# A change to a kernel

A Trainium2 kernel in raw Bass. Each change is traced through the code before it is run; then its result is given, and at the end why.

## The inputs

From the reference program:

~~~python
D_MODEL = 2048
BATCH = 1
SEQ = 256
DEPTH = 1
HEAD_DIM = 128
MIX_WIDTH = D_MODEL
A_HEADS = MIX_WIDTH // (2 * HEAD_DIM)
B_HEADS = MIX_WIDTH // (2 * HEAD_DIM)
A_WIDTH = A_HEADS * HEAD_DIM
B_WIDTH = B_HEADS * HEAD_DIM
DIFF_DIM = HEAD_DIM // 2
IN_WIDTH = 3 * A_WIDTH + 3 * B_WIDTH
DILATED_CONFIGS = ((128, 1), (512, 4), (2048, 16))
ROPE_THETA = 500000.0
ROPE_FRACTION = 4
D_FF = ((-(-8 * D_MODEL // 3) + 255) // 256) * 256
Q_BLOCK = 128
RMS_EPS = 1e-6
SUBLN_EPS = 1e-5
NEG_INF = -1e30
RET_HEADS = 4
RET_HEAD_DIM = 256
RET_WIDTH = RET_HEADS * RET_HEAD_DIM
RET_CHUNK = 128
RET_ROPE_THETA = 10000.0
MOBA_HEADS = 8
MOBA_HEAD_DIM = 128
MOBA_WIDTH = MOBA_HEADS * MOBA_HEAD_DIM
MOBA_BLOCK = 256
MOBA_TOPK = 3
MOBA_Q_CHUNK = 64
ROT_DIM = MOBA_HEAD_DIM // 4
D_FF_2 = 5632
CONV_WIDTH = 3
EPS = 1e-6
IN_SIZES = (RET_WIDTH, RET_WIDTH, RET_WIDTH, RET_WIDTH,
            MOBA_WIDTH, MOBA_WIDTH, MOBA_WIDTH,
            D_MODEL, D_MODEL)
def setup_inputs(seed=0):
    out = dict(first_inputs(seed))
    for name, value in second_inputs(seed + 1).items():
        if name != "x":
            out[name + "_2"] = value
    return out
def setup_inputs(seed=0):
    import zlib
    import numpy as np
    out = dict(_drawn_inputs(seed))
    spreads = {}
    factors = {'lambda_qk': 8.0,
     'subln': 3.861,
     'norm_ffn': 3.301,
     'ret_norm_w_2': 3.313,
     'conv_b_2': 8.0}
    for name, (base, spread) in spreads.items():
        noise = np.random.default_rng([zlib.crc32(name.encode()), seed]).standard_normal(out[name].shape)
        drawn = base * np.exp(spread * noise) if base else spread * noise
        out[name] = __import__('jax').numpy.asarray(drawn.astype(out[name].dtype))
    for name, factor in factors.items():
        out[name] = (out[name] * factor).astype(out[name].dtype)
    return out
~~~

## The kernel

This version passes the check below. Parts that the changes do not touch are left out, as marked.

~~~python
from collections import namedtuple
from contextlib import ExitStack
import numpy as np
import concourse.bass as bass
from concourse import mybir
from concourse.alu_op_type import AluOpType as ALU
F32 = mybir.dt.float32
F32R = mybir.dt.float32r
ACT = mybir.ActivationFunctionType
AX_X = mybir.AxisListType.X
P = 128
S = 256
TOK = S // P
D = 2048
KD = D // P
N = 512
C = 4
Q = D // N
FF = 5632
NF = FF // N
HD = 128
RD = 256
RING = 4
# ... lines 24 to 27 left out
           "R": (0, 1024, 2048, 3072), "M": (4096, 5120, 6144)}
GR_COL, GM_COL = 7168, 9216
KIND = "AABBRRMM"
# ... lines 31 to 42 stand in the diff
UNIT_MERGES = (1, 2, 3)
P3_ROUNDS = (1, 7)
# ... lines 45 to 53 stand in the diff
    if r not in UNIT_ROUNDS:
        return tiles_of(*("qkvg" if KIND[r] == "R" else "qkv"))
    if KIND[r] == "R":
        return tiles_of("q", "k") + pair_order(("round", r))
# ... lines 58 to 61 left out
def program():
# ... lines 63 to 65 left out
    def ffn(which):
# ... lines 67 to 83 left out
FFN1_T, FFN1_DOWN_T = STAGE_T["ffn1", 0], STAGE_T["ffn1", NF]
FFN2_T, FFN2_DOWN_T = STAGE_T["ffn2", 0], STAGE_T["ffn2", NF]
Unit = namedtuple("Unit", "b_group a_group bank")
# ... lines 87 to 97 stand in the diff
ROUNDS_1 = [r for r in UNIT_ROUNDS if r < 4]
S_PHASES = (["rounds1"] if ROUNDS_1 else []) + ["ffn1", "rounds2", "ffn2"]
# ... lines 100 to 102 left out
    return stage[0] if stage[0] in ("ffn1", "ffn2") else "rounds2"
# ... lines 104 to 109 left out
def attention_steps():
# ... lines 111 to 116 left out
    steps = {0: early(1, 7),
# ... lines 118 to 134 left out
Y_SLOTS = 2
G_ATTN1, G_FFN1, G_ATTN2, G_FFN2, G_FINAL, G_RET, G_SUBLN = 0, 16, 32, 48, 64, 80, 88
N_GAINS = 89
def keys_of(kind, qt):
# ... lines 139 to 145 stand in the diff
    count = [0] * RAW_SLOTS
    def load(weight, row, col, release, slots=RING):
        slot = min(range(slots), key=lambda k: free[k])
        loads.append(Load(weight, row, col, slot, free[slot]))
# ... lines 150 to 161 left out
    def with_products(order, a_weight, a_col, b_weight, b_col, down_weight=None, down_row=0, slots=RING):
        b = len(steps)
        at = {name: b + k for k, name in enumerate(order)}
        where = {"B11": (a_weight, 0, a_col), "B12": (b_weight, 0, b_col),
                 "B21": (a_weight, N, a_col), "B22": (b_weight, N, b_col),
# ... lines 167 to 175 stand in the diff
                here[name] = load(*where[name], release.get(name, at.get(name)), slots)
            return here[name]
# ... lines 178 to 184 stand in the diff
    def ffn(which, down_weight, a_weight, a_col, b_weight, b_col):
        free[RING:] = [len(steps) + 9] * (RAW_SLOTS - RING)
# ... lines 187 to 221 left out
        if n:
            down("w_out_2", (n - 1) * N)
# ... lines 224 to 229 stand in the diff
    pairs = {}
    def group(key, pair):
        pairs[key] = pair, count[pair]
        count[pair] += 1
    def alternate(keys, first=0):
        for k, key in enumerate(keys):
            group(key, (first + k) % 2)
    def ffn(which, first):
# ... lines 238 to 244 stand in the diff
        group((*stage, UNITS[stage].a_group), a_pair)
        group((*stage, UNITS[stage].b_group), 1 - a_pair)
        return a_pair
    def next_pair(stage, first):
        r = stage[1]
        if stage not in UNITS:
# ... lines 251 to 268 left out
        first = 1 - last
# ... lines 270 to 279 left out
def plan_misc_banks():
    used = [0] * 4
    before = {}
    def piece(key, banks):
        before[key] = {b: used[b] for b in banks}
        for b in banks:
            used[b] += 1
# ... lines 287 to 305 left out
    def steps(t0, t1):
        for t in range(t0, t1):
# ... lines 308 to 314 left out
            for phase, t_last in ((1, DOWN_T[3]), (3, MERGE_T[Q])):
                if 1 <= t - t_last < 5:
                    xt(phase, t - t_last - 1)
    for q in range(Q):
        xt(0, q)
    steps(0, FFN1_T + 1)
# ... lines 321 to 327 stand in the diff
    steps(ROUND_T[4], MERGE_T[1])
    for n in range(Q):
        piece(("merge", n), (0, 1))
    steps(MERGE_T[1], FFN2_T + 1)
# ... lines 332 to 337 left out
def build(nc, ins, out):
    ctx = ExitStack()
    base = DMA_SCRATCH + 128
    def place(name, shape, dtype, at):
        return nc.alloc_sbuf_tensor_at(name, shape, dtype, offset=at)
    KB = 1024
    raw = place("w_raw", [P, RING, C, N], F32, base)
    w_hi = place("w_hi", [P, RING, C, N], F32R, base + 32 * KB)
    w_lo = place("w_lo", [P, RING, C, N], F32R, base + 64 * KB)
    x = place("x", [P, TOK, D], F32, base + 96 * KB)
    xt_hi = place("xt_hi", [P, KD, S], F32R, base + 112 * KB)
    xt_lo = place("xt_lo", [P, KD, S], F32R, base + 128 * KB)
    ph = base + 144 * KB
# ... lines 351 to 368 left out
    ht_hi = place("ht_hi", [P, C, S], F32R, ph)
    ht_lo = place("ht_lo", [P, C, S], F32R, ph + 4 * KB)
# ... lines 371 to 373 left out
    hid = place("hid", [P, TOK, N], F32, ph + 12 * KB)
    s1_hi = place("s1_hi", [P, 4, C, P], F32R, ph + 16 * KB)
    s1_lo = place("s1_lo", [P, 4, C, P], F32R, ph + 24 * KB)
# ... lines 377 to 382 stand in the diff
    qt2 = place("q_t2", [P, C, S], F32, ph + 20 * KB)
    kt2 = place("k_t2", [P, C, S], F32, ph + 24 * KB)
# ... lines 385 to 414 left out
    at = ph + 75 * KB
# ... lines 416 to 421 left out
    ident = small("ident", P)
# ... lines 423 to 429 left out
    rstd = small("rstd", 6, TOK)
# ... lines 431 to 444 left out
    acc = ctx.enter_context(nc.psum_tensor("acc", [P, 2, TOK, N], F32))
    misc = ctx.enter_context(nc.psum_tensor("misc", [P, 4, N], F32))
    def sem(name):
        return ctx.enter_context(nc.semaphore(name))
    raw_ready = [sem(f"raw_ready{i}") for i in range(RAW_SLOTS)]
    hi_ready = sem("hi_ready")
    lo_ready = sem("lo_ready")
    first_hi_ready = sem("first_hi_ready")
    first_lo_ready = sem("first_lo_ready")
    tile_used = sem("tile_used")
    pair_read = [sem("pair0_read"), sem("pair1_read")]
    drained = [sem(f"misc{b}_drained") for b in range(4)]
# ... lines 457 to 492 left out
    hid_turned = sem("hid_turned")
    hid_hi_done = sem("hid_hi_done")
# ... lines 495 to 498 left out
    ub_turned = sem("ub_turned")
# ... lines 500 to 506 left out
    hid_ready = sem("hid_ready")
    sum_ready = sem("weight_sum_ready")
# ... lines 509 to 514 stand in the diff
    p7_copied = sem("p7_copied")
    silu_gate_done = sem("silu_gate_done")
    ret_gate_done = sem("ret_gate_done")
# ... lines 518 to 521 left out
    before = plan_misc_banks()
    loads, steps, sums, more_free = plan_weights()
    pairs = plan_pairs()
    def raw_tile(slot):
        return raw[:, slot] if slot < RING else raw_more[:, slot - RING]
    def pair_of(key):
        return pairs[key][0]
    def group_read(eng, key):
        pair, count = pairs[key]
        eng.wait_ge(pair_read[pair], count + 1)
    def bank_read(eng, key, b):
        eng.wait_ge(drained[b], before[key][b] + 1)
    def nth(stage):
        return SUM_STAGES.index(stage) + 1
# ... lines 536 to 559 left out
    block = ctx.enter_context(nc.Block())
# ... lines 561 to 574 left out
        for tok in range(TOK):
# ... lines 576 to 581 left out
    def _(pool):
# ... lines 583 to 587 left out
        pool.wait_ge(tile_used, 1)
# ... lines 589 to 591 left out
        pool.wait_ge(tile_used, FFN1_T + 1)
        load(final_row[:], ins["norm_final"].partition_broadcast(P), row_loaded)
        pool.wait_ge(lo_ready, more_free[1] + 1)
# ... lines 595 to 597 left out
        pool.wait_ge(tile_used, STEP[("ffn2", NF - 1), "P4"] + 1)
        load(final_row[:], ins["final_norm_w_2"].partition_broadcast(P), row_loaded)
    @block.tensor
    def _(pe):
        def products(t, parts, first=True, last=True, shared=False, between=None, signal=tile_used):
            if t >= FIRST:
                pe.wait_ge(lo_ready, t + 1)
            firsts = first if isinstance(first, list) else [first] * len(parts)
            for (bank, hi, lo), first in zip(parts, firsts):
                if between is not None and bank is parts[-1][0]:
                    between()
                for j in range(C):
                    if t < FIRST:
                        pe.wait_ge(first_lo_ready, C * t + j + 1)
                    nc.tensor.matmul(bank, hi[:, j, :], w_hi[:, t % RING, j, :], start=first and j == 0, stop=False,
                                     skip_group_check=shared)
                    nc.tensor.matmul(bank, hi[:, j, :], w_lo[:, t % RING, j, :], start=False, stop=False,
                                     skip_group_check=shared)
# ... lines 616 to 621 stand in the diff
        def pair_banks(pair):
            return [acc[:, pair, tok, :] for tok in range(TOK)]
        def pair_free(key):
            pair, count = pairs[key]
            if count:
                pe.wait_ge(pair_read[pair], count)
        def bank_free(b, use):
            if isinstance(use, int) and use == 0:
                return
            pe.wait_ge(drained[b], use)
        def banks_free(key):
            for b, use in before[key].items():
                bank_free(b, use)
# ... lines 635 to 641 left out
        def xt_piece(phase, q):
# ... lines 643 to 648 left out
            turn(x[:, :, q * N:(q + 1) * N], banks).then_inc(xt_turned, 1)
# ... lines 650 to 768 left out
        def project(t0, key, phase=None, a=(xt_hi, xt_lo), tiles=Q, after=None, wait=None, between=None):
# ... lines 770 to 780 left out
        def down(t0, what, i, a_hi, a_lo, after=None):
            for n in range(Q):
                key = (what, i, n)
# ... lines 784 to 787 left out
        first, second = slice(0, P), slice(P, S)
        def pair_step(t, name, n, forms, s_hi, s_lo, banks, opened, free):
            def start(*letters):
                new = [c not in opened for c in letters]
                for c in letters:
                    if c not in opened and c in free:
                        free[c]()
                opened.update(letters)
                return new
            if name in ("G2", "G3", "U2", "U3"):
                cs = slice(C * int(name[1]), C * int(name[1]) + C)
# ... lines 799 to 801 left out
                    pe.wait_ge(p5_copied, n)
                products(t, both([banks[c] for c in letters], xt_hi[:, cs], xt_lo[:, cs]), first=start(*letters),
# ... lines 804 to 816 stand in the diff
            else:
                cs = slice(0, C) if name == "P1" else slice(C, 2 * C)
                rows = second if name == "P4" else first
                hi, lo = xt_hi[:, cs, rows], xt_lo[:, cs, rows]
            products(t, [(banks[letter], hi, lo)], first=new, shared=True)
        def ffn_iteration(ffn, i, s_hi, s_lo, ready, after):
            stage = (f"ffn{ffn}", i)
            sums_key, misc_key = (*stage, "sums"), (f"sums{ffn}", i)
            alpha, epsilon = pair_banks(pair_of(sums_key))
            beta, gamma, zeta = (misc[:, b, :] for b in range(3))
            banks = {"alpha": alpha, "beta": beta, "gamma": gamma, "zeta": zeta, "epsilon": epsilon}
# ... lines 828 to 831 left out
            for k, name in enumerate(order_of(ffn, i)):
                t = STEP[stage, name]
                if name[0] == "D":
                    key = (f"ffn{ffn}_down", i - 1, int(name[1]))
# ... lines 836 to 871 left out
        def y_ready(i):
            if KIND[i] == "B":
                for b in (2, 3):
                    pe.wait_ge(drained[b], before[("out", i)][b] + 1)
            else:
                pe.wait_ge(drained[3], before[("values", i, 3)][3] + 1)
# ... lines 878 to 889 left out
            block_down(i)
        def hid_turn(i):
# ... lines 892 to 905 stand in the diff
        project(FFN1_T + 4, ("ffn1", 0, "b"))
        for i in range(1, NF):
            ffn_iteration(1, i, s1_hi, s1_lo, ht_ready, ffn1_after(i))
        ht_ready(NF - 1)
# ... lines 910 to 921 left out
        def ret_ready():
            for r in (4, 5):
                for b in (2, 3):
                    pe.wait_ge(drained[b], before[("out", r)][b] + 1)
        def moba_ready():
            pe.wait_ge(drained[3], before[("values", 7, 3)][3] + 1)
# ... lines 928 to 942 left out
        def merge_down(t, n, after=None, a=(mg_hi, mg_lo)):
# ... lines 944 to 990 left out
        for tok in range(TOK):
            for n in range(Q):
# ... lines 993 to 996 left out
                rows = slice(tok * P, (tok + 1) * P)
# ... lines 998 to 1000 left out
    def _(act):
        def split(t):
            if t >= STEPS:
                return
            if t in sums:
                act.wait_ge(sum_ready, sums[t].count)
            else:
                act.wait_ge(raw_ready[steps[t].slot], steps[t].count)
            if t < FIRST:
                for j in range(C):
                    nc.scalar.activation(w_hi[:, t, j], raw_tile(steps[t].slot)[:, j], ACT.Copy).then_inc(
                        first_hi_ready, 1)
# ... lines 1013 to 1019 stand in the diff
            pair = pair_of(key)
            act.wait_ge(tile_used, t + 1)
            copy(dst[:, 0, :], acc[:, pair, 0, :], scales[:, 0:1], func)
            copy(dst[:, 1, :], acc[:, pair, 1, :], scales[:, 1:2], func).then_inc(pair_read[pair], 1)
        def s_hi_piece(phase, dst, src):
            act.wait_ge(s_sum_ready, S_PHASES.index(phase) + 1)
            copy(dst[:], src[:]).then_inc(s_hi_done, 1)
        def xt_hi_piece(phase, q):
            act.wait_ge(xt_turned, 4 * phase + q + 1)
            gain = {0: gains[:, G_ATTN1:], 1: gains[:, G_FFN1:], 2: gain2[:, :], 3: gains[:, G_FFN2:]}[phase]
            banks = (0, 1) if q % 2 == 0 else (2, 3)
# ... lines 1031 to 1045 left out
        def attention(t):
            for r in range(8):
# ... lines 1048 to 1122 left out
                if 3 <= s < 7:
                    h = s - 3
                    act.wait_ge(values_done, HEAD0[r] + h + 1)
                    if KIND[r] == "B":
                        copy(ybuf[:, :, h * HD:(h + 1) * HD],
                             misc[:, 3, 0:S].rearrange("p (a b) -> p a b", a=TOK)).then_inc(drained[3], 1)
                    else:
# ... lines 1130 to 1133 left out
                        copy(dst, misc[:, 3, 0:S]).then_inc(yhi_done, 1)
                if KIND[r] == "B" and s == 6:
                    act.wait_ge(drained[3], before[("values", r, 3)][3] + 1)
# ... lines 1137 to 1143 left out
                if KIND[r] == "B" and s == 8:
                    act.wait_ge(y_turned, r - 1)
                    for b in range(2):
# ... lines 1147 to 1163 stand in the diff
            if t not in UNIT_STEP:
                return
            stage, name = UNIT_STEP[t]
            kind, r = stage
            scale = rstd[:, 0, :] if kind == "round" and r < 4 else rstd[:, 3, :]
            alpha, epsilon = misc[:, UNITS[stage].bank, :], acc[:, pair_of(unit_keys(stage)[1]), 1, :]
            dst_a, dst_b = pair_results(stage)
            def a_free():
# ... lines 1172 to 1178 left out
                else:
                    act.wait_ge(stage_turned, 2 * r)
                    if KIND[r] == "M":
                        for h in range(2):
                            bank_read(act, ("scores", 5, h), h)
            def b_free():
                if kind == "merge":
# ... lines 1186 to 1192 stand in the diff
                plain = r not in UNIT_ROUNDS
                for j in range(2):
# ... lines 1195 to 1198 left out
                    if t == turn_steps(r)[j]:
                        act.wait_ge(stage_turned, 2 * r + j + 1)
                        dst = (qt1, kt1)[j] if r < 4 else (qt2, kt2)[j]
                        copy(dst[:, 0:2, :], misc[:, 0, :].rearrange("p (a b) -> p a b", a=2)).then_inc(drained[0], 1)
                if (plain or KIND[r] != "R") and t == (ROUND_T[r] + 11 if plain else STEP[("round", r), "v3"]):
                    read_group(t, ("round", r, 2), v1 if r < 4 else v2, rs)
        def start(t):
            if t in (0, 1):
                for q in (2 * t, 2 * t + 1):
                    act.wait_ge(x_loaded[q], 16)
                    for tok in range(TOK):
                        square_sum(0, tok, q)
            if t == 2:
                root(0)
                act.wait_ge(lam_sums_ready, 1)
                nc.scalar.activation(lams[:, 2:4], lams[:, 0:2], ACT.Exp).then_inc(lam_exp_done, 1)
                act.wait_ge(rstd_ready, 1)
                act.wait_ge(sub8_done, 1)
# ... lines 1217 to 1230 left out
        copy(sub8[:, :], gains[:, G_SUBLN:G_SUBLN + 1], 1.0 - LAM_INIT).then_inc(sub8_done, 1)
# ... lines 1232 to 1235 left out
        for t in range(FFN1_T):
            if t in (0, 1):
                xt_hi_piece(0, t + 2)
            split(t + LEAD)
            pieces(t)
            if ROUNDS_1 and t == 5:
                s_hi_piece("rounds1", sa_hi, sa_sum)
# ... lines 1243 to 1259 stand in the diff
                pieces(FFN1_T)
            if k == 1:
                root(1)
            if k == 3:
                act.wait_ge(rstd_ready, 2)
# ... lines 1265 to 1286 stand in the diff
            x_quarter(act, 2, k)
            for tok in range(TOK):
# ... lines 1289 to 1390 left out
        for i in range(1, NF):
            for k, name in enumerate(order_of(2, i)):
# ... lines 1393 to 1400 left out
                if k == 2:
                    act.wait_ge(tile_used, STAGE_T["ffn2", i])
# ... lines 1403 to 1411 left out
        for tok in range(TOK):
# ... lines 1413 to 1419 left out
            for q in range(2):
                xs = x[:, tok, q * N:(q + 1) * N]
                copy(xs, xs, rstd[:, 5, tok:tok + 1]).then_inc(out_act_ready, 1)
# ... lines 1423 to 1427 left out
    def _(dve):
        links = [0]
        def link(ins_):
            ins_.then_inc(dve_link, 1)
# ... lines 1432 to 1440 stand in the diff
                    weight_sum(later)
            if t >= STEPS:
                return
            if t not in sums:
                dve.wait_ge(raw_ready[steps[t].slot], steps[t].count)
            if t < FIRST:
                for j in range(C):
                    dve.wait_ge(first_hi_ready, C * t + j + 1)
                    nc.vector.tensor_tensor(w_lo[:, t, j], raw_tile(steps[t].slot)[:, j], w_hi[:, t, j].bitcast(F32),
                                            ALU.subtract).then_inc(first_lo_ready, 1)
                dve.wait_ge(first_lo_ready, C * (t + 1))
# ... lines 1452 to 1459 stand in the diff
            return nc.vector.scalar_tensor_tensor(out=dst, in0=src, scalar=gain, in1=hi.bitcast(F32),
                                                  op0=ALU.mult, op1=ALU.subtract)
        def xt_lo_piece(phase, q):
            gain = {0: gains[:, G_ATTN1:], 1: gains[:, G_FFN1:], 2: gain2[:, :], 3: gains[:, G_FFN2:]}[phase]
            banks = (0, 1) if q % 2 == 0 else (2, 3)
            for j in range(C):
# ... lines 1466 to 1470 left out
                if j % 2:
                    end.then_inc(drained[banks[j // 2]], 1)
        def pair_read_by_dve(t, name, order, n, scale, banks, dst_a, dst_b, read):
            alpha, beta, gamma, zeta, epsilon = banks
            def plus(dst, bank, tok):
                return nc.vector.scalar_tensor_tensor(out=dst, in0=bank, scalar=scale[:, tok:tok + 1], in1=dst,
                                                      op0=ALU.mult, op1=ALU.add)
# ... lines 1478 to 1484 stand in the diff
            blocks = complete(order).get(name, ())
            if "zeta" in blocks:
                dve.wait_ge(p6_added, n)
                dve.wait_ge(tile_used, t + 1)
                done(plus(dst_b[:, 0, :], zeta, 0), "zeta")
            if "epsilon" in blocks:
                dve.wait_ge(p7_copied, n)
                dve.wait_ge(tile_used, t + 1)
                done(nc.vector.scalar_tensor_tensor(out=dst_b[:, 1, :], in0=epsilon, scalar=scale[:, 1:2],
                                                    in1=dst_a[:, 1, :], op0=ALU.mult, op1=ALU.add), "epsilon")
            if "beta" in blocks:
                dve.wait_ge(p1_copied, n)
                dve.wait_ge(tile_used, t + 1)
                done(plus(dst_a[:, 0, :], beta, 0), "beta")
            if "gamma" in blocks:
                dve.wait_ge(p7_copied, n)
                dve.wait_ge(tile_used, t + 1)
                done(plus(dst_a[:, 1, :], gamma, 1), "gamma")
        def pair_of_columns(t):
# ... lines 1504 to 1508 left out
            bank = UNITS[stage].bank
            banks = (misc[:, bank, :], *pair_tiles(a_key), *pair_tiles(b_key))
            read = {"epsilon": pair_read[pair_of(b_key)], "gamma": pair_read[pair_of(a_key)]}
            pair_read_by_dve(t, name, pair_order(stage), nth(stage), scale, banks, *pair_results(stage), read)
            if name == "P7":
                dve.wait_ge(p7_copied, nth(stage))
                dve.sem_inc(drained[bank], 1)
        def s_sums(phase, xt_phase, a_all, dst):
# ... lines 1517 to 1521 left out
            a11, a12, a21, a22 = (a_all[:, k * C:(k + 1) * C, tok * P:(tok + 1) * P]
                                  for tok in range(TOK) for k in range(2))
            nc.vector.tensor_tensor(dst[:, 2], a11, a21, ALU.subtract)
            link(nc.vector.tensor_tensor(dst[:, 0], a21, a22, ALU.add))
            link(nc.vector.tensor_tensor(dst[:, 1], dst[:, 0], a11, ALU.subtract))
            nc.vector.tensor_tensor(dst[:, 3], a12, dst[:, 1], ALU.subtract).then_inc(s_sum_ready, 1)
# ... lines 1528 to 1533 stand in the diff
            xs = x[:, :, n * N:(n + 1) * N]
            nc.vector.tensor_tensor(xs, acc[:, pair], xs, ALU.add).then_inc(pair_read[pair], 1)
        def gain_quarter(q):
# ... lines 1537 to 1540 left out
        def variance(zn):
# ... lines 1542 to 1548 left out
            nc.vector.tensor_scalar(var[:, zn, :], var[:, zn, :], 1.0 / D, 1e-6, ALU.mult,
                                    ALU.add).then_inc(var_ready, 1)
        def inverse(zn):
            dve.wait_ge(sd_ready, zn + 1)
            if zn != 3:
                nc.vector.reciprocal(rstd[:, zn, :], sd[:, zn, :]).then_inc(rstd_ready, 1)
# ... lines 1555 to 1739 left out
        def start(t):
            if t == 2:
                variance(0)
                dve.wait_ge(lam_loaded, 16)
                link(nc.vector.tensor_tensor(lq[:, 0:4:2, :], lq[:, 0:4:2, :], lq[:, 1:4:2, :], ALU.mult))
                nc.vector.tensor_reduce(lams[:, 0:2], lq[:, 0:4:2, :], AX_X, ALU.add).then_inc(lam_sums_ready, 1)
                inverse(0)
                dve.wait_ge(lam_exp_done, 1)
                link(nc.vector.tensor_tensor(nlam[:, :], lams[:, 3:4], lams[:, 2:3], ALU.subtract))
                link(nc.vector.tensor_scalar(nlam[:, :], nlam[:, :], -LAM_INIT, None, ALU.add))
                dve.wait_ge(ropes_loaded, 16 * 2)
                dve.wait_ge(sub8_done, 1)
            if attention_part(0, t) == 0:
                dve.wait_ge(tables_loaded, 16 * 3)
# ... lines 1754 to 1783 left out
        def gated(t):
            group_read(dve, ("ffn1", 0, "a"))
            dve.wait_ge(tile_used, t + 1)
# ... lines 1787 to 1793 left out
            dve.sem_inc(hid_ready, 1)
        def results_read(ffn, i, t, name, dst_a, dst_b):
            stage = (f"ffn{ffn}", i)
            alpha, epsilon = pair_tiles((*stage, "sums"))
            banks = (alpha, misc[:, 0, :], misc[:, 1, :], misc[:, 2, :], epsilon)
            read = {"zeta": drained[2], "epsilon": pair_read[pair_of((*stage, "sums"))], "beta": drained[0],
                    "gamma": drained[1]}
            pair_read_by_dve(t, name, order_of(ffn, i), nth(stage), rstd[:, 1 if ffn == 1 else 4, :], banks, dst_a, dst_b,
                             read)
        def gated_sums(i):
            bank_read(dve, ("sums1", i), 2)
# ... lines 1805 to 1810 stand in the diff
                minus_hi(lo[:, 2 * b:2 * b + 2, :], misc[:, b, :].rearrange("p (a b) -> p a b", a=2),
                         hi[:, 2 * b:2 * b + 2, :]).then_inc(drained[b], 1)
        for k in range(8):
# ... lines 1814 to 1817 left out
            if k == 1:
                variance(1)
# ... lines 1820 to 1844 stand in the diff
            add_group(t, ("ffn1_down", NF - 1, k))
            if k > 0:
# ... lines 1847 to 1889 left out
        def merged_lo(n, hi=mg_hi, lo=mg_lo):
# ... lines 1891 to 1942 left out
        def product_lo(i, hi=h2_hi, lo=h2_lo):
# ... lines 1944 to 1988 left out
        for tok in range(TOK):
# ... lines 1990 to 2032 left out
        "ident": np.eye(P, dtype=f32), "mask_a": by_tile(off(times > 0)), "mult_a": by_tile(times),
# ... lines 2034 to 2043 left out
    rows = [inputs[n].reshape(-1, P) for n in
            ("norm_attn", "norm_ffn", "attn_norm_w_2", "ffn_norm_w_2", "norm_final", "ret_norm_w_2", "subln")]
# ... lines 2046 to 2055 left out
~~~

## The check

Each version is built for the chip and then run in the instruction-level simulator with its race detector on. The run must end, and the outputs must be finite and agree with the reference within bounds. A version can fail by a data race, a semaphore race, a deadlock, NaN or inf, wrong values, a read of memory that it has not written, or a refusal by the build. The simulator fills memory that was never written with NaN and refuses most reads of bytes that still belong to an earlier tile.

## Change 1, to the kernel above

~~~diff
--- before.py
+++ after.py
@@ -31,12 +31,15 @@
 HEADS = [2 if k == "R" else 4 for k in KIND]
 HEAD0 = [sum(HEADS[:r]) for r in range(len(KIND))]
 ORDER = "P1 P3 P5 G2 U2 P6 U3 P7 G3 P2 P4 D0 D1 D2 D3".split()
-ORDER_FIRST1 = "P1 P3 P5 U2 P6 G2 U3 P7 G3 P2 P4 D0 D1 D2 D3".split()
+ORDER_WIDE = "P1 E1 G3 P3 D0 P5 E5 D1 E46 P6 D2 P7 E73 P2 P4 U3 D3".split()
 ORDER_FIRST2 = "P1 G2 P5 G3 P3 U2 P6 U3 P7 P2 P4 D0 D1 D2 D3".split()
 ORDER_PAIR = "P1 G2 P5 U2 P3 P6 U3 P7 G3 P2 P4".split()
 ORDER_PAIR_P3 = "P1 P3 P5 G2 P6 G3 P7 U2 U3 P2 P4".split()
-T_FORMS = {"P5": ("B11", "B12"), "P6": ("B11", "B22"), "P7": ("B12", "B22"), "P4": ("B11", "B21")}
-RAW_FORMS = {"P1": "B11", "P3": "B22", "P2": "B21"}
+T_FORMS = {"P5": ("B11", "B12"), "P6": ("B11", "B22"), "P7": ("B12", "B22"), "P4": ("B11", "B21"),
+           "E5": ("G2", "U2"), "E46": ("G2", "U2"), "E73": ("U2", "U2")}
+RAW_FORMS = {"P1": "B11", "P3": "B22", "P2": "B21", "E1": "G2"}
+WIDE_FORMS = {"E1": (("alpha", (0, 0), 0), ("beta", (0, 1), 2)), "E5": (("epsilon", 0, 0),),
+              "E46": (("alpha", 1, 0), ("gamma", (1, 1), 2)), "E73": (("alpha", 2, 0), ("zeta", 3, 2))}
 S_FORMS = {"P5": 0, "P6": 1, "P7": 2, "P3": 3}
 RAW_SLOTS = 6
 UNIT_ROUNDS = (1, 2, 4, 5, 6, 7)
@@ -45,9 +48,11 @@
 def pair_order(stage):
     return ORDER_PAIR_P3 if stage[0] == "round" and stage[1] in P3_ROUNDS else ORDER_PAIR
 def order_of(ffn, i):
-    if i == 1:
-        return ORDER_FIRST1 if ffn == 1 else ORDER_FIRST2
-    return ORDER
+    if ffn == 1:
+        return ORDER_WIDE if i < NF - 1 else ORDER
+    return ORDER_FIRST2 if i == 1 else ORDER
+def last_of(order, *names):
+    return max((name for name in names if name in order), key=order.index)
 def tiles_of(*letters, n=Q):
     return [f"{c}{j}" for c in letters for j in range(n)]
 def round_order(r):
@@ -87,11 +92,11 @@
 UNITS = {("round", r): Unit(2, 3, 2) if KIND[r] == "R" else Unit(0, 1, 1) for r in UNIT_ROUNDS}
 UNITS.update({("merge", n): Unit(0, 1, 2) for n in UNIT_MERGES})
 def complete(order):
-    parts = {"zeta": ("P3", "U2", "U3", "P6"), "epsilon": ("P5", "U2", "U3", "P7"),
-             "beta": ("G2", "G3", "P2"), "gamma": ("G2", "G3", "P4", "P7")}
+    parts = {"zeta": ("P3", "E73", "U2", "U3", "P6", "E46"), "epsilon": ("P5", "E5", "U2", "U3", "P7", "E73"),
+             "beta": ("E1", "G2", "G3", "P2"), "gamma": ("E46", "G2", "G3", "P4", "P7", "E73")}
     done = {}
     for block, names in parts.items():
-        done.setdefault(max(names, key=order.index), []).append(block)
+        done.setdefault(last_of(order, *names), []).append(block)
     return done
 UNIT_STEP = {STEP[stage_, name_]: (stage_, name_) for stage_ in UNITS for name_ in pair_order(stage_)}
 SUM_STAGES = [stage_ for stage_, names_ in PROGRAM if "P1" in names_]
@@ -139,7 +144,7 @@
     return (qt + 1) * P if kind == "M" else S
 Load = namedtuple("Load", "weight row col slot release")
 Step = namedtuple("Step", "slot count")
-Sum = namedtuple("Sum", "count slot other other_count made")
+Sum = namedtuple("Sum", "count slot other other_count made name")
 def plan_weights():
     loads, steps, sums, more_free = [], [], {}, {}
     free = [-1] * RAW_SLOTS
@@ -167,9 +172,12 @@
                  "G2": (a_weight, 2 * N, a_col), "G3": (a_weight, 3 * N, a_col),
                  "U2": (b_weight, 2 * N, b_col), "U3": (b_weight, 3 * N, b_col)}
         where.update({f"D{n}": (down_weight, down_row, n * N) for n in range(Q)})
-        made = {name: at[name] - (2 if len(order) == len(ORDER_PAIR) and name in ("P7", "P4") else 1) for name in T_FORMS}
+        two_ahead = {11: ("P7", "P4"), len(ORDER_WIDE): ('E73', 'P6', 'P7')}.get(len(order), ())
+        made = {name: at[name] - (2 if name in two_ahead else 1) for name in T_FORMS if name in at}
         release = {"B11": at["P4"], "B12": at["P7"], "B22": max(at["P3"], made["P6"], made["P7"]),
                    "B21": max(at["P2"], made["P4"])}
+        if "E1" in at:
+            release.update({"G2": at["E46"], "U2": at["E73"]})
         here = {}
         def need(name):
             if name not in here:
@@ -178,7 +186,7 @@
         for name in order:
             if name in T_FORMS:
                 mine, other = need(T_FORMS[name][0]), need(T_FORMS[name][1])
-                sums[at[name]] = Sum(len(sums) + 1, mine.slot, other.slot, other.count, made[name])
+                sums[at[name]] = Sum(0, mine.slot, other.slot, other.count, made[name], name)
                 steps.append(Step(mine.slot, None))
             else:
                 steps.append(need(RAW_FORMS.get(name, name)))
@@ -224,6 +232,10 @@
     down("w_out_2", (Q - 1) * N)
     ffn(2, "w_ffn_down_2", "w_ffn_up_2", 0, "w_ffn_up_2", FF)
     assert len(steps) == STEPS
+    count = 0
+    for t in sorted(sums, key=lambda t: (sums[t].made, t)):
+        count += 2 if sums[t].name == "E46" else 1
+        sums[t] = sums[t]._replace(count=count)
     return loads, steps, sums, more_free
 def plan_pairs():
     count = [0, 0]
@@ -238,7 +250,11 @@
         alternate([(f"ffn{which}", 0, "a"), (f"ffn{which}", 0, "b")], first)
         for i in range(1, NF):
             group((f"ffn{which}", i, "sums"), first)
-            alternate([(f"ffn{which}_down", i - 1, n) for n in range(Q)], first)
+            if order_of(which, i) is ORDER_WIDE:
+                for n in range(Q):
+                    group((f"ffn{which}_down", i - 1, n), 1 - first)
+            else:
+                alternate([(f"ffn{which}_down", i - 1, n) for n in range(Q)], first)
         alternate([(f"ffn{which}_down", NF - 1, n) for n in range(Q)], first)
     def unit(stage, first):
         a_pair = 1 - first if pair_order(stage) is ORDER_PAIR_P3 else first
@@ -321,7 +337,11 @@
     for i in range(NF):
         if i:
             piece(("sums1", i), (0, 1, 2))
-        piece(("ffn1", i), (0, 1))
+        if i < NF - 1:
+            for half in range(2):
+                piece(("ffn1", i, half), (3,))
+        else:
+            piece(("ffn1", i), (0, 1))
     for q in range(3):
         xt(2, q)
     xt(2, 3)
@@ -377,6 +397,10 @@
     raw_more = place("w_raw_more", [P, RAW_SLOTS - RING, C, N], F32, ph + 40 * KB)
     a_sum = place("a_sum", [P, 2 * C, S], F32, ph + 40 * KB)
     s_sum = place("s_sum", [P, 4, C, P], F32, ph + 48 * KB)
+    wide_hi = place("wide_hi", [P, 4, 2, P], F32R, ph + 59 * KB)
+    wide_lo = place("wide_lo", [P, 4, 2, P], F32R, ph + 63 * KB)
+    a_sum_wide = place("a_sum_wide", [P, C, S], F32, ph)
+    wide_sum = place("wide_sum", [P, 4, 2, P], F32, ph + 4 * KB)
     ot_hi = place("ot_hi", [P, 8, S], F32R, ph)
     ot_lo = place("ot_lo", [P, 8, S], F32R, ph + 8 * KB)
     stage2 = place("qk_stage2", [P, TOK, N], F32, ph + 16 * KB)
@@ -509,6 +533,9 @@
     s_sum_ready = sem("s_sum_ready")
     s_hi_done = sem("s_hi_done")
     s_lo_done = sem("s_lo_done")
+    wide_sum_ready = sem("wide_sum_ready")
+    wide_hi_done = sem("wide_hi_done")
+    wide_lo_done = sem("wide_lo_done")
     p1_copied = sem("p1_copied")
     p5_copied = sem("p5_copied")
     p6_added = sem("p6_added")
@@ -616,6 +643,17 @@
                     end = nc.tensor.matmul(bank, lo[:, j, :], w_hi[:, t % RING, j, :], start=False,
                                            stop=last and j == C - 1, skip_group_check=shared)
             end.then_inc(signal, 1)
+        def wide_products(t, parts):
+            pe.wait_ge(lo_ready, t + 1)
+            for bank, hi, lo, j0, new in parts:
+                for j in range(2):
+                    nc.tensor.matmul(bank, hi[:, j, :], w_hi[:, t % RING, j0 + j, :], start=new and j == 0, stop=False,
+                                     skip_group_check=True)
+                    nc.tensor.matmul(bank, hi[:, j, :], w_lo[:, t % RING, j0 + j, :], start=False, stop=False,
+                                     skip_group_check=True)
+                    end = nc.tensor.matmul(bank, lo[:, j, :], w_hi[:, t % RING, j0 + j, :], start=False, stop=True,
+                                           skip_group_check=True)
+            end.then_inc(tile_used, 1)
         def both(banks, a_hi, a_lo):
             return [(bank, a_hi[:, :, tok * P:(tok + 1) * P], a_lo[:, :, tok * P:(tok + 1) * P])
                     for tok, bank in enumerate(banks)]
@@ -804,13 +842,26 @@
                          shared=True, between=p5_is_copied if late else None)
                 opened.add(name[0])
                 return
+            if name in ("P6", "E46"):
+                pe.wait_ge(p1_copied, n)
+            if name in ("P7", "E73"):
+                pe.wait_ge(p6_added, n)
+            if name in WIDE_FORMS:
+                parts = []
+                for letter, form, j0 in WIDE_FORMS[name]:
+                    new = start(letter)[0]
+                    if isinstance(form, tuple):
+                        cs, rows = slice(2 * C + 2 * form[1], 2 * C + 2 * form[1] + 2), (first, second)[form[0]]
+                        hi, lo = xt_hi[:, cs, rows], xt_lo[:, cs, rows]
+                    else:
+                        pe.wait_ge(wide_lo_done, 1)
+                        hi, lo = wide_hi[:, form], wide_lo[:, form]
+                    parts.append((banks[letter], hi, lo, j0, new))
+                wide_products(t, parts)
+                return
             letter = {"P1": "alpha", "P6": "alpha", "P7": "alpha", "P5": "epsilon", "P3": "zeta", "P2": "beta",
                       "P4": "gamma"}[name]
             new = start(letter)
-            if name == "P6":
-                pe.wait_ge(p1_copied, n)
-            if name == "P7":
-                pe.wait_ge(p6_added, n)
             if name in S_FORMS:
                 pe.wait_ge(s_lo_done, forms)
                 hi, lo = s_hi[:, S_FORMS[name]], s_lo[:, S_FORMS[name]]
@@ -892,14 +943,25 @@
             pe.wait_ge(hid_ready, i + 1)
             banks_free(("ffn1", i))
             turn(hid, (0, 1)).then_inc(hid_turned, 1)
+        def hid_turn_half(i, half):
+            pe.wait_ge(hid_ready, i + 1)
+            banks_free(("ffn1", i, half))
+            for j in (2 * half, 2 * half + 1):
+                for tok in range(TOK):
+                    end = nc.tensor.transpose(misc[:, 3, j % 2 * S + tok * P:j % 2 * S + (tok + 1) * P],
+                                              hid[:, tok, j * P:(j + 1) * P], ident[:, :])
+            end.then_inc(hid_turned, 1)
         def ht_ready(i):
+            if i < NF - 1:
+                bank_read(pe, ("ffn1", i, 1), 3)
+                return
             for b in (0, 1):
                 bank_read(pe, ("ffn1", i), b)
         def ffn1_after(i):
             def after(k, name):
-                if i == 1 and name == "P5":
-                    hid_turn(0)
-                if name == ("D2" if i < NF - 1 else "D1"):
+                if k < 2:
+                    hid_turn_half(i - 1, k)
+                if i == NF - 1 and name == "D1":
                     hid_turn(i)
             return after
         project(FFN1_T, ("ffn1", 0, "a"), 1, after=small_pieces)
@@ -1013,7 +1075,8 @@
                 return
             if t >= RING:
                 act.wait_ge(tile_used, t - RING + 1)
-            nc.scalar.activation(w_hi[:, t % RING], raw_tile(steps[t].slot), ACT.Copy).then_inc(hi_ready, 1)
+            rows = slice(0, 2) if t in sums and sums[t].name == "E5" else slice(0, C)
+            nc.scalar.activation(w_hi[:, t % RING, rows], raw_tile(steps[t].slot)[:, rows], ACT.Copy).then_inc(hi_ready, 1)
         def copy(dst, src, scale=1.0, func=ACT.Copy, **kw):
             return nc.scalar.activation(dst, src, func, scale=scale, **kw)
         def read_group(t, key, dst, scales, func=ACT.Copy):
@@ -1147,17 +1210,17 @@
                         copy(yt_hi[:, r % Y_SLOTS, 2 * b:2 * b + 2, :],
                              misc[:, 2 + b, :].rearrange("p (a b) -> p a b", a=2), sub8[:, 0:1]).then_inc(out_hi_done, 1)
         ysquares = [0]
-        def pair_read_by_act(t, name, n, scale, banks, dst_a, dst_b, a_free, b_free):
+        def pair_read_by_act(t, name, order, n, scale, banks, dst_a, dst_b, a_free, b_free):
             alpha, epsilon = banks
-            if name == "P1":
+            if name == last_of(order, "P1", "E1"):
                 act.wait_ge(tile_used, t + 1)
                 a_free()
                 copy(dst_a[:, 0, :], alpha, scale[:, 0:1]).then_inc(p1_copied, 1)
-            if name == "P5":
+            if name == last_of(order, "P5", "E5"):
                 act.wait_ge(tile_used, t + 1)
                 b_free()
                 copy(dst_b[:, 0, :], epsilon, scale[:, 0:1]).then_inc(p5_copied, 1)
-            if name == "P7":
+            if name == last_of(order, "P7", "E73"):
                 act.wait_ge(tile_used, t + 1)
                 copy(dst_a[:, 1, :], alpha, scale[:, 1:2]).then_inc(p7_copied, 1)
         def pair_of_columns(t):
@@ -1186,7 +1249,7 @@
                     act.wait_ge(merged_ready, r)
                 elif KIND[r] != "R":
                     act.wait_ge(stage_turned, 2 * r)
-            pair_read_by_act(t, name, nth(stage), scale, (alpha, epsilon), dst_a, dst_b, a_free, b_free)
+            pair_read_by_act(t, name, pair_order(stage), nth(stage), scale, (alpha, epsilon), dst_a, dst_b, a_free, b_free)
         def projections(t):
             for r in range(8):
                 rs = rstd[:, 0, :] if r < 4 else rstd[:, 3, :]
@@ -1243,17 +1306,21 @@
         def silu_gate(i, tok):
             bank_read(act, ("sums1", i), tok)
             nc.scalar.activation(gate[:, tok, :], gate[:, tok, :], ACT.Silu).then_inc(silu_gate_done, 1)
+        def hid_hi_half(i, half):
+            act.wait_ge(hid_turned, 2 * i + half + 1)
+            copy(ht_hi[:, 2 * half:2 * half + 2, :],
+                 misc[:, 3, :].rearrange("p (a b) -> p a b", a=2)).then_inc(hid_hi_done, 1)
         def hid_hi(i, dst=ht_hi):
-            act.wait_ge(hid_turned, i + 1)
+            act.wait_ge(hid_turned, 2 * (NF - 1) + 1)
             for b in range(2):
                 copy(dst[:, 2 * b:2 * b + 2, :],
                      misc[:, b, :].rearrange("p (a b) -> p a b", a=2)).then_inc(hid_hi_done, 1)
         def products_read(ffn, i, t, name, dst_a, dst_b):
             stage = (f"ffn{ffn}", i)
-            pair_read_by_act(t, name, nth(stage), rstd[:, 1 if ffn == 1 else 4, :],
+            pair_read_by_act(t, name, order_of(ffn, i), nth(stage), rstd[:, 1 if ffn == 1 else 4, :],
                              pair_tiles((*stage, "sums")), dst_a, dst_b,
                              lambda: act.wait_ge(hid_ready if ffn == 1 else ua_turned, i),
-                             lambda: act.wait_ge(hid_turned if ffn == 1 else ub_turned, i))
+                             lambda: act.wait_ge(*((hid_turned, 2 * i) if ffn == 1 else (ub_turned, i))))
         for k in range(8):
             split(FFN1_T + k + LEAD)
             if k == 0:
@@ -1265,22 +1332,21 @@
                 read_group(FFN1_T + k, ("ffn1", 0, "a"), gate, rstd[:, 1, :], ACT.Silu)
             if k == 4:
                 s_hi_piece("ffn1", s1_hi, s_sum)
+                act.wait_ge(wide_sum_ready, 1)
+                copy(wide_hi[:], wide_sum[:]).then_inc(wide_hi_done, 1)
         for i in range(1, NF):
             for k, name in enumerate(order_of(1, i)):
                 t = STEP[("ffn1", i), name]
                 split(t + LEAD)
                 products_read(1, i, t, name, gate, hid)
-                if i == 1 and name == "U2":
-                    hid_hi(0)
-                if name == "P4":
-                    silu_gate(i, 0)
-                if name == "D0":
-                    silu_gate(i, 1)
+                if k < 2:
+                    hid_hi_half(i - 1, k)
+                silus = ('U3', 'D3') if i < NF - 1 else ("P4", "D0")
+                for tok in range(TOK):
+                    if name == silus[tok]:
+                        silu_gate(i, tok)
                 if i == NF - 1 and name == "D1":
                     hid_hi(i, ht_last_hi)
-                if i < NF - 1 and name == "D3":
-                    act.wait_ge(tile_used, t + 1)
-                    hid_hi(i)
         for k in range(4):
             t = FFN1_DOWN_T + k
             split(t + LEAD)
@@ -1432,9 +1498,20 @@
             links[0] += 1
             dve.wait_ge(dve_link, links[0])
         def weight_sum(t):
-            dve.wait_ge(raw_ready[sums[t].other], sums[t].other_count)
-            mine = raw_tile(sums[t].slot)
-            nc.vector.tensor_tensor(mine, raw_tile(sums[t].other), mine, ALU.subtract).then_inc(sum_ready, 1)
+            form = sums[t]
+            dve.wait_ge(raw_ready[form.other], form.other_count)
+            mine, other = raw_tile(form.slot), raw_tile(form.other)
+            low, high = slice(0, 2), slice(2, C)
+            if form.name == "E5":
+                nc.vector.tensor_tensor(mine[:, low], other[:, low], mine[:, low], ALU.subtract).then_inc(sum_ready, 1)
+            elif form.name == "E46":
+                nc.vector.tensor_tensor(mine[:, low], other[:, high], mine[:, low], ALU.subtract).then_inc(sum_ready, 1)
+                dve.wait_ge(sum_ready, form.count - 1)
+                nc.vector.tensor_tensor(mine[:, high], mine[:, high], mine[:, low], ALU.subtract).then_inc(sum_ready, 1)
+            elif form.name == "E73":
+                nc.vector.tensor_tensor(mine[:, low], mine[:, high], mine[:, low], ALU.subtract).then_inc(sum_ready, 1)
+            else:
+                nc.vector.tensor_tensor(mine, other, mine, ALU.subtract).then_inc(sum_ready, 1)
         def split(t):
             for later in (t + 1, t + 2):
                 if later in sums and sums[later].made == t:
@@ -1452,8 +1529,9 @@
                 dve.sem_inc(lo_ready, 1)
                 return
             dve.wait_ge(hi_ready, t + 1 - FIRST)
-            nc.vector.tensor_tensor(w_lo[:, t % RING], raw_tile(steps[t].slot), w_hi[:, t % RING].bitcast(F32),
-                                    ALU.subtract).then_inc(lo_ready, 1)
+            rows = slice(0, 2) if t in sums and sums[t].name == "E5" else slice(0, C)
+            nc.vector.tensor_tensor(w_lo[:, t % RING, rows], raw_tile(steps[t].slot)[:, rows],
+                                    w_hi[:, t % RING, rows].bitcast(F32), ALU.subtract).then_inc(lo_ready, 1)
         def minus_hi(dst, src, hi, gain=None):
             if gain is None:
                 return nc.vector.tensor_tensor(dst, src, hi.bitcast(F32), ALU.subtract)
@@ -1478,7 +1556,7 @@
             def done(ins_, letter):
                 if letter in read:
                     ins_.then_inc(read[letter], 1)
-            if name == "P6":
+            if name == last_of(order, "P6", "E46"):
                 dve.wait_ge(p5_copied, n)
                 dve.wait_ge(tile_used, t + 1)
                 plus(dst_b[:, 0, :], alpha, 0).then_inc(p6_added, 1)
@@ -1528,6 +1606,17 @@
         def s_lo_piece(phase, lo, hi, src):
             dve.wait_ge(s_hi_done, S_PHASES.index(phase) + 1)
             nc.vector.tensor_tensor(lo[:], src[:], hi[:].bitcast(F32), ALU.subtract).then_inc(s_lo_done, 1)
+        def wide_sums():
+            for b in (0, 1):
+                bank_read(dve, ("xt", 1, 2), b)
+            cs = slice(2 * C, 3 * C)
+            link(nc.vector.tensor_tensor(a_sum_wide[:], xt_hi[:, cs, :].bitcast(F32), xt_lo[:, cs, :].bitcast(F32), ALU.add))
+            a11, a12, a21, a22 = (a_sum_wide[:, 2 * k:2 * k + 2, tok * P:(tok + 1) * P]
+                                  for tok in range(TOK) for k in range(2))
+            nc.vector.tensor_tensor(wide_sum[:, 2], a11, a21, ALU.subtract)
+            link(nc.vector.tensor_tensor(wide_sum[:, 0], a21, a22, ALU.add))
+            link(nc.vector.tensor_tensor(wide_sum[:, 1], wide_sum[:, 0], a11, ALU.subtract))
+            nc.vector.tensor_tensor(wide_sum[:, 3], a12, wide_sum[:, 1], ALU.subtract).then_inc(wide_sum_ready, 1)
         def add_group(t, key):
             pair, n = pair_of(key), key[-1]
             dve.wait_ge(tile_used, t + 1)
@@ -1805,6 +1894,11 @@
             group_read(dve, ("ffn1", i, "sums"))
             dve.wait_ge(silu_gate_done, 2 * i)
             nc.vector.tensor_tensor(hid[:], hid[:], gate[:], ALU.mult).then_inc(hid_ready, 1)
+        def hid_lo_half(i, half):
+            dve.wait_ge(hid_hi_done, 2 * i + half + 1)
+            rows = slice(2 * half, 2 * half + 2)
+            minus_hi(ht_lo[:, rows, :], misc[:, 3, :].rearrange("p (a b) -> p a b", a=2),
+                     ht_hi[:, rows, :]).then_inc(drained[3], 1)
         def hid_lo(i, hi=ht_hi, lo=ht_lo):
             for b in range(2):
                 dve.wait_ge(hid_hi_done, i * 2 + b + 1)
@@ -1820,25 +1914,31 @@
                 inverse(1)
             if k == 2:
                 s_sums("ffn1", 1, a_sum, s_sum)
+            if k == 3:
+                wide_sums()
             if k == 5:
                 s_lo_piece("ffn1", s1_lo, s1_hi, s_sum)
+            if k == 6:
+                dve.wait_ge(wide_hi_done, 1)
+                nc.vector.tensor_tensor(wide_lo[:], wide_sum[:], wide_hi[:].bitcast(F32), ALU.subtract).then_inc(
+                    wide_lo_done, 1)
             if k == 7:
                 gated(t)
         for i in range(1, NF):
             for k, name in enumerate(order_of(1, i)):
                 t = STEP[("ffn1", i), name]
-                if name == "D1":
+                if k == 0 and i > 1:
+                    gated_sums(i - 1)
+                if i == NF - 1 and name == "D1":
                     gated_sums(i)
                 split(t + LEAD)
-                if i == 1 and name == "U2":
-                    hid_lo(0)
                 results_read(1, i, t, name, gate, hid)
+                if k < 2:
+                    hid_lo_half(i - 1, k)
                 if name[0] == "D":
                     add_group(t, ("ffn1_down", i - 1, int(name[1])))
                 if i == NF - 1 and name == "D1":
                     hid_lo(i, ht_last_hi, ht_last_lo)
-                if i < NF - 1 and name == "D3":
-                    hid_lo(i)
         for k in range(4):
             t = FFN1_DOWN_T + k
             split(t + LEAD)
~~~

### Trace

1. Hunks in order.
 - ORDER_WIDE (17 names), the E names, T/RAW/WIDE_FORMS: which products run.
 - order_of: FFN1 i=1..9 use ORDER_WIDE, i=10 uses ORDER. last_of is new.
 - complete(): the step at which zeta, epsilon, beta and gamma are read out.
 - Sum gets a name; two_ahead, G2/U2 releases and recomputed counts for sum_ready.
 - plan_pairs: down groups all on pair 1-first in wide iterations.
 - plan_misc_banks: ("ffn1", i, half) on misc bank 3.
 - SBUF: wide_hi, wide_lo at ph+59K and ph+63K; a_sum_wide at ph, wide_sum at ph+4K.
 - Semaphores wide_sum_ready, wide_hi_done, wide_lo_done.
 - PE: wide_products, moved p1_copied/p6_added waits, hid_turn_half, ht_ready.
 - ACT: half-row split for E5, copies keyed by last_of, hid_hi_half, silus at U3/D3.
 - DVE: weight_sum forms, half-row split, P6/E46 read, wide_sums, hid_lo_half, moved gated_sums.

2. Do the wide sums make the right products? Quarter 2 is cut in two halves of two k-tiles. With G2 low = B11', G2 high = B21', U2 low = B12', U2 high = B22': E5 makes `other[:, low] - mine[:, low]` = B12'-B11' = T1. E46 makes U2 high - T1 = T2 in low, then G2 high - T2 = -T4 in high. E73 makes U2 high - U2 low = T3, high stays B22'. The forms 0,1,2,3 are S1,S2,S3,S4 by wide_sums. alpha gets A11'·B11', S2·T2 and S3·T3, epsilon S1·T1, zeta S4·B22', gamma A22'·(-T4), beta A12'·B21'. The algebra holds.

3. Do sum_ready counts follow DVE issue order? Indices in ORDER_WIDE: P5=5, E5=6, E46=8, P6=9, P7=11, E73=12, P4=14. made: P5 4, E5 5, E46 7, P6 7, P7 9, E73 10, P4 13. At split(7), `later` is 8 then 9, so E46 (two increments) precedes P6, the same as the (made, t) sort. E46's inner wait on count-1 is met by its first instruction. Counts agree.

4. Buffers. wide_sum is 4*2*128*4 = 4 KiB at ph+4K, over ht_lo; a_sum_wide is 4 KiB over ht_hi. wide_sum is last read at k==4 (ACT) and k==6 (DVE). ht_lo's first writer is hid_lo_half(0, 0) on DVE, behind `dve.wait_ge(hid_hi_done, ...)`, so ACT's earlier copy has finished. ht_hi's first writer is ACT, which has waited on `wide_sum_ready`. wide_hi/wide_lo cover ph+59K..67K; the lines placing neighbours there are left out, so nothing rests on them.

5. misc bank 3. Half 0: the PE transposes fill columns 0..511, ACT reads after hid_turned 2i+1, DVE reads after hid_hi_done 2i+1 and increments drained[3]. Half 1's `banks_free(("ffn1", i, half))` waits for that. The bank is handed PE, ACT, DVE, PE, with no overlap.

6. hid and gate reuse at the next iteration. E1's copy to gate[:,0] waits for hid_ready i, and gated_sums(i-1) at k==0 gives it. E5's copy to hid waits for `(hid_turned, 2*i)`, reached after k=1. p1_copied comes after E1, before E46 adds to alpha; p6_added comes after P6, before P7. These close.

7. Which step completes each block? Running complete(ORDER_WIDE) with P1 0, E1 1, G3 2, P3 3, D0 4, P5 5, E5 6, D1 7, E46 8, P6 9, D2 10, P7 11, E73 12, P2 13, P4 14, U3 15, D3 16:
 - zeta: U3 (15).
 - epsilon: max of P5, E5, U3, P7, E73 = U3 (15).
 - beta: P2 (13).
 - gamma: max of E46, G3, P4, P7, E73 = P4 (14).
 So gamma is read out before epsilon.

8. Does that order matter? The epsilon read is `in0=epsilon, scalar=scale[:, 1:2], in1=dst_a[:, 1, :]` into dst_b[:,1]. It needs dst_a[:,1] to hold only the alpha copy (U3 of the recursion, P1+P6+P7) left by p7_copied. The gamma read is `plus(dst_a[:, 1, :], gamma, 1)`, in place. In ORDER, epsilon completes at P7 and gamma at P4; in ORDER_PAIR_P3 at U3 and P4, with U3 before P4. Now gamma goes first, so hid[:,1] for i=1..9 becomes up plus the whole gamma block (G3, E46, P4 products of token block 1). This is finite and wrong on every schedule.

9. Is gate[:,1] also safe against ACT? silus = ('U3','D3'), so at D3 ACT runs `silu_gate(i, 1)`: it waits for `bank_read(act, ("sums1", i), 1)`, the drained[1] increment made by gamma at P4, then rewrites gate[:,1] in place. In the old order epsilon's read of gate[:,1] was issued before gamma on DVE, so drained[1] covered it. Now that read is issued one step later, at U3, after the drained[1] increment. drained[1] says nothing about it.

10. Does another ACT wait cover the read? Between U3 and D3, ACT has only split(D3+LEAD).
 - Its tile_used wait is for D3+LEAD-RING+1, a PE count. PE requires lo_ready only of steps DVE has already split, and its other waits up to U3 (`p5_copied` among them) are met before epsilon.
 - DVE's own order at U3 is split(U3+LEAD), then `dve.wait_ge(tile_used, t + 1)`, then zeta, then epsilon. The last lo_ready it gave out before epsilon is the one for U3+LEAD. The first lo_ready after epsilon belongs to D3+LEAD, which itself waits for ACT's hi_ready of that tile.
 - raw_ready for D3+LEAD cannot depend on that tile's own low part.
 - The sum_ready branch would also be met by sums DVE made by then; the next iteration's P1, E1 and G3 are not sums. LEAD's value is left out, but no wait shown reaches past epsilon.
 - The pair_read increment from epsilon (`done(..., "epsilon")`) is not waited on by ACT before the silu. PE needs it only when the pair opens again for the next sums; the wide down groups are all on the other pair.
 Hence DVE's read of gate[:,1] and ACT's in-place write are unordered. The engines run independently, and unsynchronised access to one memory is a hazard, as the Trainium skill's "Trainium Architecture — The Big Picture" states.

11. Is the U3-step silu of gate[:,0] similar? It waits for drained[0], from beta at P2. DVE's zeta touches dst_b[:,0] and misc 2 only, and epsilon reads gate[:,1] only. No conflict there.

12. Does gated_sums hide it? It waits for `silu_gate_done, 2 * i` and runs on DVE after epsilon; it orders the multiply, not the epsilon read against the silu. The last iteration, i=10, uses ORDER and is sound.

13. Weighing: one misplaced U3 gives two faults. The values are wrong in all of i=1..9, visible only at the final comparison. The unordered DVE read and ACT write of gate[:,1,:] arises already at i=1, with no closing wait under any schedule, and the race detector meets it during the run. No build refusal or earlier stop was found. Forecast: a data race on gate, with wrong values behind it should the detector not report it.

Verdict before the run: it fails with a data race (chance of passing: 4 in 100).

### Result

The version failed with a data race.

~~~text
RaceCondition: Single-core race (core 0)
READ(gate_76) without proper synchronization with prior op WRITE(gate_76) which is Activation instruction #302, but this READ is only synchronized with Activation instructions through #299.
Prior Instruction I-14521 : ACT Activation wait:S[misc1_drained]>=23 out=[dt.float32@gate_76_set+512:[[1024, 128], [1, 512]]] in=[dt.float32@gate_76_set+512:[[1024, 128], [1, 512]], 0, 1, 0] func=ActivationFunctionType.Silu  update:S[silu_gate_done]++1
Current Instruction I-17590 : DVE TensorScalarPtr wait:S[tile_used]>=94 out=[dt.float32@hid_77_set+512:[[1024, 128], [1, 512]]] in=[dt.float32@acc_set+1536:[[2048, 128], [1, 512]], dt.float32@rstd_129_set+3:[[12, 128], [1, 1]], dt.float32@gate_76_set+512:[[1024, 128], [1, 512]]] op0=AluOpType.mult reverse0=False op1=AluOpType.add reverse1=False apply_transpose=False is_tensor_scalar_addr=False is_scalar_tensor_tensor=True is_tensor_tensor_scan=False negate_second_output=False  update:S[pair1_read]++1
~~~

## Trying a fix

Steps 8 to 10. ACT #302 is the silu waiting for `misc1_drained` >= 23, which gamma raises; DVE I-17590, waiting for `tile_used` >= 94, is the epsilon read of gate. U3 after P4 in ORDER_WIDE sets both faults; moving it before P4 restores the read order.

~~~diff
--- before.py
+++ after.py
@@ -32,5 +32,5 @@
 HEAD0 = [sum(HEADS[:r]) for r in range(len(KIND))]
 ORDER = "P1 P3 P5 G2 U2 P6 U3 P7 G3 P2 P4 D0 D1 D2 D3".split()
-ORDER_WIDE = "P1 E1 G3 P3 D0 P5 E5 D1 E46 P6 D2 P7 E73 P2 P4 U3 D3".split()
+ORDER_WIDE = "P1 E1 G3 P3 D0 P5 E5 D1 E46 P6 D2 P7 E73 P2 U3 P4 D3".split()
 ORDER_FIRST2 = "P1 G2 P5 G3 P3 U2 P6 U3 P7 P2 P4 D0 D1 D2 D3".split()
 ORDER_PAIR = "P1 G2 P5 U2 P3 P6 U3 P7 G3 P2 P4".split()
~~~

Zeta and epsilon now complete at U3 (14), gamma at P4 (15), and the silu of token block 1 stays at D3 (16). The `misc1_drained` increment then follows epsilon's read on DVE, and epsilon sees only the alpha copy. P4's sum is made at 14, which also releases B21; with six slots every reuse still precedes its need. The length stays 17. The risks are left-out placements near `wide_hi` and a fault the first one hid. Chance of passing: 84 in 100.

The patched version passed the check.

The pass confirms that both the race and step 8's wrong values are gone; the patched version was not run on a chip. It cures the fault by order alone: no wait is added and every wide product stays. It gives up a little slack in the buffers: B11 is released at index 15 instead of 14, B21 at 14 instead of 13. The try's claim that every slot reuse still precedes its need rests on lines of `plan_weights` that are left out; the pass settles it for the simulator. The printed `ORDER`, `ORDER_FIRST2`, `ORDER_PAIR` and `ORDER_PAIR_P3` complete epsilon before gamma and need no mending.

## Why change 1 failed

The deciding rule comes from the code's semaphores: an increment covers only what its engine did, or had waited for, before it. `ORDER` completed epsilon at P7 and gamma at P4, which protected the same lines before the change. The second fault has its own rule: an in-place add belongs after the last read that needs the old value. A chip can be harmed too, since its engines run independently.

The trace in hindsight. Steps 7, 9 and 10 decide the case. Step 10 rested partly on the left-out value of `LEAD`; the detector's report settles that no wait covered the read in that run.

Step 6 is false in one place: "`gated_sums(i-1)` at k==0 gives it" does not hold for i=1, where `if k == 0 and i > 1` skips it and `gated(t)` at k == 7 makes the increment. The conclusion stands.

Step 10's clause that the next iteration's P1, E1 and G3 are not sums does not fit i=9: i=10 uses `ORDER`, whose P5 at index 2 is a sum. That sum is made one split before its own step, so before epsilon even if it is step D3+LEAD, and the conclusion stands.

The wrong values of step 8 follow from the code, but the race stopped the failing version before any comparison. Step 4 left the neighbours of `wide_hi` and `wide_lo` open; the patched version keeps both placements, and its pass settles them for the simulator.

To carry over. When a schedule list is reordered and a helper derives read-out steps from it, recompute the order of those reads. Check that an in-place rewrite by another engine still waits for an increment that is ordered after the last read of the old bytes, and that a rewrite by the same engine still comes after that read.
